# A change to a kernel

A Trainium2 kernel in raw Bass. Each change is traced through the code before it is run; then its result is given, and at the end why.

## The inputs

From the reference program:

~~~python
D_MODEL = 1024
BATCH = 1
SEQ = 512
DEPTH = 2
CHUNK = 64
MEM_LEN = 256
Q_BLOCK = 128
RMS_EPS = 1e-6
NEG_INF = -1e30
FOX_HEAD_DIM = 64
FOX_HEADS = (D_MODEL // 2) // FOX_HEAD_DIM
DIFF_QK_DIM = 64
DIFF_V_DIM = 2 * DIFF_QK_DIM
DIFF_HEADS = (D_MODEL // 2) // DIFF_V_DIM
ATTN_IN_WIDTH = 3 * FOX_HEADS * FOX_HEAD_DIM + FOX_HEADS + DIFF_HEADS * (4 * DIFF_QK_DIM + DIFF_V_DIM)
MLSTM_HEADS = 4
MLSTM_V_DIM = D_MODEL // MLSTM_HEADS
MLSTM_QK_DIM = MLSTM_V_DIM // 2
MLSTM_CONV = 4
MLSTM_IN_WIDTH = 2 * MLSTM_HEADS * MLSTM_QK_DIM + 2 * MLSTM_HEADS * MLSTM_V_DIM + 2 * MLSTM_HEADS
XATTN_HEADS = 4
XATTN_HEAD_DIM = D_MODEL // XATTN_HEADS
D_FF = 256 * math.ceil(8 * D_MODEL / 3 / 256)
FFN_CONV = 3
N_EVEN = (DEPTH + 1) // 2
N_ODD = DEPTH // 2
DEPTH_2 = 1
A_WIDTH = D_MODEL // 2
A_HEAD = 64
A_HEADS = A_WIDTH // A_HEAD
A_DECAY_RANK = 64
A_ICLR_RANK = 64
A_GATE_RANK = 128
GN_EPS = 64e-5
B_WIDTH = D_MODEL // 2
B_BLOCKS = 8
B_BLOCK = B_WIDTH // B_BLOCKS
def setup_inputs(seed=0):
    out = dict(first_inputs(seed))
    for name, value in second_inputs(seed + 1).items():
        if name != "x":
            out[name + "_2"] = value
    return out
def setup_inputs(seed=0):
    import zlib
    import numpy as np
    out = dict(_drawn_inputs(seed))
    spreads = {}
    factors = {'xattn_norm': 8.0,
     'mem_norm': 3.641,
     'diff_lk1': 4.104,
     'diff_lq2': 4.137,
     'mlstm_b_i': 62.53,
     'mlstm_head_norm': 3.059,
     'w2_2': 2.888,
     'a0_2': 3.747,
     'lnx_g_2': 8.0,
     'lnx_b_2': 18.074,
     'b_rgate_2': 26.23,
     'b_igate_2': 6.768,
     'b_rg_2': 8.49,
     'b_re_2': 10.85,
     'g_final_2': 9.606,
     'conv_b_2': 2.695,
     'g_ffn_2': 2.857,
     'b_ada_f_2': 3.122}
    for name, (base, spread) in spreads.items():
        noise = np.random.default_rng([zlib.crc32(name.encode()), seed]).standard_normal(out[name].shape)
        drawn = base * np.exp(spread * noise) if base else spread * noise
        out[name] = __import__('jax').numpy.asarray(drawn.astype(out[name].dtype))
    for name, factor in factors.items():
        out[name] = (out[name] * factor).astype(out[name].dtype)
    return out
~~~

## The kernel

This version passes the check below. Parts that the changes do not touch are left out, as marked.

~~~python
import math
from contextlib import ExitStack
import concourse.bass as bass
import numpy as np
from concourse import mybir
ACT = mybir.ActivationFunctionType
ALU = mybir.AluOpType
AX = mybir.AxisListType
F32 = mybir.dt.float32
F32R = mybir.dt.float32r
I32 = mybir.dt.int32
P = 128
T = 512
D = 1024
KT = D // P
# ... lines 16 to 47 left out
class WeightRing:
    def __init__(self, slots, slots_r, ready):
        self.slots, self.slots_r, self.ready, self.loads = slots, slots_r, ready, [0] * len(slots)
class Units:
    def __init__(self, ring, ap):
        self.ring, self.ap = ring, ap
        self.n, self.per, _, self.width = ap.shape
# ... lines 55 to 59 left out
    def load(self, sp, i, s):
        sp.dma_start(self.ring.slots[s][:, 0:self.width], self.ap[i, s]).then_inc(self.ring.ready[s], 16)
    def wait(self, pe, i, s):
        pe.wait_ge(self.ring.ready[s], 16 * (self.base[s] + 1) + 16 * i)
    def tile(self, s, k, m, w):
        return self.ring.slots[s][:, k * w + m * P:k * w + (m + 1) * P]
    def rows(self, s, k, w, c0, c1):
        return self.ring.slots[s][:, k * w + c0:k * w + c1]
# ... lines 68 to 73 left out
class Own:
    def __init__(self, eng, sem, i=0, per=0):
        self.eng, self.sem, self.base, self.n = eng, sem, i * per, 0
# ... lines 77 to 79 left out
    def wait(self):
        self.eng.wait_ge(self.sem, self.base + self.n)
class Core:
# ... lines 83 to 118 left out
    def clear(self, numbers):
        numbers = sorted(numbers)
        first = numbers[0]
        for a, b in zip(numbers, numbers[1:] + [None]):
            if b != a + 1:
                self.nc.gpsimd.sem_clear(range(first, a + 1))
                first = b
    def stage(self, ctx, tag):
        nc = self.nc
        sem = lambda name: self.flag(ctx, name)
        sb = lambda name, shape, dt=F32: ctx.enter_context(nc.sbuf_tensor(f"{tag}_{name}", shape, dt))
        return sem, sb
    def col(self, name, j=0, rows=P):
        c = self.where[name] + j
        return self.vecs[0:rows, c:c + 1]
    def cols(self, name, n, rows=P):
        c = self.where[name]
        return self.vecs[0:rows, c:c + n]
    def col_at(self, name, j, rows=P):
        return self.vecs[0:rows, bass.ds(j + self.where[name], 1)]
class Split:
    def __init__(self, hi, lo):
        self.hi, self.lo = hi, lo
    def cut(self, a, b):
        return Split(self.hi[:, a:b], self.lo[:, a:b])
def split_products(nc, out, left, right, first, last):
    nc.tensor.matmul(out, left.hi, right.hi, start=first, stop=False)
    nc.tensor.matmul(out, left.hi, right.lo, start=False, stop=False)
    return nc.tensor.matmul(out, left.lo, right.hi, start=False, stop=last)
def split_xn(g, lo):
    return [Split(g.xn_r[:, k, :], lo[1][:, k, :]) for k in range(KT)]
class Norm:
    def __init__(self, g, ctx, gain, shift=None, out=None, lo=None, early=False):
# ... lines 152 to 163 left out
        self.lo = None if lo is None else lo[0]
        if lo is not None:
            self.rounded, self.split_dve, self.split_pool = (g.flag(ctx, n) for n in ("rounded", "split_dve", "split_pool"))
            self.split = split_xn(g, lo)
# ... lines 168 to 183 left out
    def scalar_rest(self, act):
        g = self.g
        if self.lo is not None:
            for k in range(KT):
                act.wait_ge(self.scaled, k + 1)
                g.nc.scalar.activation(self.split[k].hi, self.lo[:, k, :], ACT.Copy).then_inc(self.rounded, 1)
# ... lines 190 to 212 left out
    def vector(self, dve):
# ... lines 214 to 218 left out
        if self.lo is not None:
            for k in range(KT):
                g.nc.vector.scalar_tensor_tensor(self.lo[:, k, :], g.x[:, k, :], self.gain[:, k:k + 1], self.rstd[:, :],
                                                 ALU.mult, ALU.mult).then_inc(self.scaled, 1)
                if k % 2:
                    dve.wait_ge(self.rounded, k)
                    g.nc.vector.tensor_tensor(self.split[k - 1].lo, self.lo[:, k - 1, :], self.split[k - 1].hi,
                                              ALU.subtract).then_inc(self.split_dve, 1)
# ... lines 227 to 230 left out
    def gpsimd(self, pool):
        for k in range(1, KT, 2):
            pool.wait_ge(self.rounded, k + 1)
            self.g.nc.gpsimd.tensor_tensor(self.split[k].lo, self.lo[:, k, :], self.split[k].hi, ALU.subtract).then_inc(self.split_pool, 1)
    def wait_tile(self, eng, k):
        eng.wait_ge((self.split_dve, self.split_pool)[k % 2], k // 2 + 1)
    def wait(self, eng):
        if self.lo is not None:
            eng.wait_ge(self.split_dve, KT // 2)
            eng.wait_ge(self.split_pool, KT // 2)
        else:
            eng.wait_ge(self.xn_ready, KT)
# ... lines 243 to 258 left out
def stage_setup(g, coming):
    nc = g.nc
    with ExitStack() as ctx:
# ... lines 262 to 266 left out
        step = g.flag(ctx, "step")
# ... lines 268 to 279 left out
        def _(pool):
            for t, value in ((g.ident, 0.0), (g.mean_all, 1.0 / D), (g.mean_256, 1.0 / 256), (g.mean_128, 1.0 / 128),
                             (g.ones, 1.0), (g.head_sum, 0.0), (g.causal, 0.0), (g.causal_T, 0.0), (g.chunked, 0.0)):
                nc.gpsimd.memset(t[:, :], value).then_inc(made, 1)
            for j, value in enumerate((RMS_EPS, 1e-12, 64e-5)):
# ... lines 285 to 311 left out
            nc.scalar.activation(g.std[:, :], g.bank[7][:, :], ACT.Sqrt, bias=g.eps[:, 0:1]).then_inc(std_ready, 1)
            act.wait_ge(dots_summed, 1)
            nc.scalar.activation(lam[:, :], g.bank[1][:, 0:2], ACT.Exp).then_inc(dots_exp, 1)
        @block.tensor
        def _(pe):
            pe.wait_ge(filled, 1)
            for k in range(KT):
                pe.wait_ge(squared, k + 1)
                nc.tensor.matmul(g.bank[7][:, :], g.mean_all[:, :], g.square[:, k % 2, :],
                                 start=(k == 0), stop=(k == KT - 1)).then_inc(summed, 1)
            pe.wait_ge(dots, 2)
            nc.tensor.matmul(g.bank[1][:, 0:2], g.ones[:, :], prod[:, :], start=True, stop=True).then_inc(dots_summed, 1)
        @block.vector
        def _(dve):
            dve.wait_ge(vecs_in, 16)
            for j in range(2):
                nc.vector.tensor_tensor(prod[:, j:j + 1], g.col("diff_l", 2 * j), g.col("diff_l", 2 * j + 1),
                                        ALU.mult).then_inc(dots, 1)
            own = Own(dve, step)
            dve.wait_ge(std_ready, 1)
            own.did(nc.vector.reciprocal(g.rstd[:, :], g.std[:, :]))
            dve.wait_ge(dots_exp, 1)
            own.did(nc.vector.scalar_tensor_tensor(g.neg_lam[:, :], lam[:, 1:2], -LAMBDA_INIT, lam[:, 0:1],
                                                   ALU.add, ALU.subtract))
def stage_dense_residual(g, units, coming, src, gate=None, columns=None):
    nc = g.nc
    units.begin()
    rounds = units.n
    with ExitStack() as ctx:
        sem, sb = g.stage(ctx, f"dense{units.base[0]}")
        w_rounded, s_rounded, w_split, s_split, used, done, read, passed = (
            sem(n) for n in ("w_rounded", "s_rounded", "w_split", "s_split", "used", "product_done", "bank_read", "passed"))
# ... lines 344 to 350 stand in the diff
                    k = 2 * i + b
                    step(i, b, k, slice(k, k + 1) if isinstance(i, int) else bass.ds(k, 1))
            both(0)
            if between:
                between(eng)
            with eng.Fori(1, rounds - 1) as i:
# ... lines 357 to 364 stand in the diff
                for b in range(2):
                    sp.wait_ge(w_split, 2 * i + b - 1)
                    units.load(sp, i, b)
                    for s in more[2 * b:2 * b + 2]:
                        beside.load(sp, i, s)
            if beside:
                places = range(beside.PLACES)
                beside.first_loads(sp)
                with sp.Fori(1, beside.rounds) as i:
                    both(i, places)
                for i in range(beside.rounds, rounds):
                    both(i, places[0:beside.n - beside.PLACES * i])
            else:
                with sp.Fori(1, rounds) as i:
                    both(i)
            sp.wait_ge(w_split, 2 * rounds)
# ... lines 381 to 412 stand in the diff
                if not last:
                    mm.then_inc(used, 1)
            steps(pe, step)
        @block.vector
        def _(dve):
            def step(i, b, k, tile):
                dve.wait_ge(s_rounded, k + 1)
# ... lines 420 to 425 stand in the diff
            for m in range(KT):
                dve.wait_ge(done, m + 1)
                here = g.x[:, m, :]
                if gate is None:
                    nc.vector.tensor_tensor(here, g.bank[m][:, :], here, ALU.add).then_inc(read, 1)
                else:
                    nc.vector.scalar_tensor_tensor(here, g.bank[m][:, :], gate[:, m:m + 1], here, ALU.mult, ALU.add).then_inc(read, 1)
            if beside:
                beside.end(dve)
FOX_UNITS = tuple(range(DIFF_HEADS, DIFF_HEADS + FOX_PAIRS))
UNITS = FOX_PAIRS + DIFF_HEADS
LOGITS = ((6, 0, ((3, 0),)), (7, 1, ((3, 0),)), (3, 0, ((2, 0), (0, 384))), (4, 1, ((2, 0), (0, 384))),
          (5, 0, ((1, 0),)), (2, 1, ((1, 0),)))
NLOG = len(LOGITS)
LOGITS_READ = {bank: n + 1 for n, (bank, _, _) in enumerate(LOGITS)}
PROJECTED = (3, 4, 5)
TURN_EVEN, TURN_ODD, VALUES, V_TURNED, HEAD_MEAN = 0, 1, 0, 1, 7
BLOCKS = (3, 2, 1, 0)
def stage_attention(g, units, coming):
    nc = g.nc
    units.begin()
    scale = HALF ** -0.5
    maps = [2 if u in FOX_UNITS else 1 for u in range(UNITS)]
    groups = [4 * sum(maps[:u]) for u in range(UNITS + 1)]
    heads_before = lambda u: min(u, DIFF_HEADS)
    place = lambda u: u - DIFF_HEADS if u in FOX_UNITS else FOX_PAIRS + u
    STARTS = (0, 32, 64, 96)
    K = STARTS[-1] + FOX_HEADS
    ROWS = (slice(0, 32 + FOX_HEADS), slice(HALF, K))
    with ExitStack() as ctx:
        sem, sb = g.stage(ctx, "attention")
# ... lines 457 to 460 left out
        values_done, mixed, step = sem("values_done"), sem("mixed"), sem("step")
# ... lines 462 to 467 left out
        w_rounded, w_split, passed = sem("w_rounded"), sem("w_split"), sem("passed")
        norm = Norm(g, ctx, g.cols("mix_norm0", KT), lo=two_names(nc, ctx, "attention_xn_lo", [P, KT, T]), early=True)
# ... lines 470 to 499 left out
        def _(pe):
            def project(u, j, tiles=range(KT)):
                if u == 0:
                    pe.wait_ge(w_split, j + 1)
                else:
                    if j == 0:
                        pe.wait_ge(w_split, u + 3)
# ... lines 507 to 512 left out
            def logits(u):
# ... lines 514 to 517 left out
                for one, two in zip(LOGITS[0::2], LOGITS[1::2]):
                    if one[0] == PROJECTED[2]:
                        pe.wait_ge(vT_ready, u + 1)
                    for n, (qb, c) in enumerate(one[2]):
                        keys = (qb + 1) * P
                        for bank, m, _ in (one, two):
                            half = slice(m * HALF, (m + 1) * HALF)
# ... lines 525 to 535 left out
            def values(u):
                for turned in (turned_even, turned_odd):
                    pe.wait_ge(turned, groups[u + 1] // 2)
                for kb in range(TT):
                    for m in range(maps[u]):
                        own = slice(m * HALF, (m + 1) * HALF) if u in FOX_UNITS else slice(0, P)
# ... lines 542 to 549 left out
            def turn(u, m):
# ... lines 551 to 553 left out
                for n, qb in enumerate(BLOCKS):
# ... lines 555 to 610 left out
        def _(act):
            def round_weights(u):
                units.wait(act, u // 2, u % 2)
                nc.scalar.activation(w[u % 2].hi, whole[u % 2], ACT.Copy).then_inc(w_rounded, 1)
            def read_queries(u):
                act.wait_ge(proj_done, 3 * u + 1)
                nc.scalar.activation(qT[:, :], g.bank[PROJECTED[0]][:, :], ACT.Copy, scale=scale).then_inc(q_ready, 1)
            def read_values(u):
                act.wait_ge(proj_done, 3 * u + 3)
                nc.scalar.activation(vT[:, :], g.bank[PROJECTED[2]][:, :], ACT.Copy).then_inc(vT_ready, 1)
            def exponentials(u):
                for j, (bank, m, places) in enumerate(LOGITS):
# ... lines 623 to 628 left out
            def turned(u, m):
                for n, qb in ((0, 3), (2, 1)):
                    act.wait_ge(turned_done, groups[u] + 4 * m + n + 1)
                    nc.scalar.activation(probs_T[:, m, 0:qb + 1, qb * P:(qb + 1) * P],
                                         g.bank[TURN_EVEN][:, 0:(qb + 1) * P].rearrange("p (a b) -> p a b", b=P),
                                         ACT.Copy).then_inc(turned_even, 1)
            def read_mixed(u):
                act.wait_ge(values_done, u + 1)
                nc.scalar.activation(g.mix[:, place(u), :], g.bank[VALUES][:, :], ACT.Copy).then_inc(mixed, 1)
# ... lines 638 to 645 left out
            nc.scalar.activation(w_forget.hi, g.cols("w_forget", KT * FOX_HEADS), ACT.Copy).then_inc(forget_rounded, 1)
            units.wait(act, 0, 0)
            nc.scalar.activation(first_part(w[0].hi, 0), first_part(whole[0], 0), ACT.Copy).then_inc(w_rounded, 1)
            norm.scalar_rest(act)
            for j in range(1, 3):
                nc.scalar.activation(first_part(w[0].hi, j), first_part(whole[0], j), ACT.Copy).then_inc(w_rounded, 1)
            act.wait_ge(mem_summed, 1)
            nc.scalar.activation(g.square[:, 1, 0:MEM], g.bank[0][:, 0:MEM], ACT.Sqrt, bias=g.eps[:, 0:1]).then_inc(mem_std, 1)
            for t, t_r in ((g.ident, eye_r), (g.causal, causal_r), (g.chunked, chunked_r)):
                mask = nc.scalar.activation(t_r[:, :], t[:, :], ACT.Copy)
# ... lines 656 to 662 left out
            nc.scalar.activation(F_r[:, :], g.bank[0][0:K, :], ACT.Copy).then_inc(sums_rounded, 1)
# ... lines 664 to 681 left out
        def _(pool):
            def rest(u):
                pool.wait_ge(w_rounded, u + 3)
                pool.sem_inc(passed, 1)
                nc.gpsimd.tensor_tensor(w[u % 2].lo, whole[u % 2], w[u % 2].hi, ALU.subtract).then_inc(w_split, 1)
            def first_rest(j):
                pool.wait_ge(w_rounded, j + 1)
                nc.gpsimd.tensor_tensor(first_part(w[0].lo, j), first_part(whole[0], j), first_part(w[0].hi, j), ALU.subtract)\
                  .then_inc(w_split, 1)
# ... lines 691 to 693 left out
            nc.gpsimd.tensor_tensor(w_forget.lo, g.cols("w_forget", KT * FOX_HEADS), w_forget.hi, ALU.subtract).then_inc(forget_split, 1)
# ... lines 695 to 705 left out
        def _(dve):
# ... lines 707 to 714 left out
            nc.vector.tensor_scalar(z[:, :], g.bank[6][0:FOX_HEADS, :], g.col("fox_bf", rows=FOX_HEADS), None, ALU.add).then_inc(gate_read, 1)
# ... lines 716 to 729 left out
            def split_sums():
                dve.wait_ge(sums_rounded, 1)
                for first in STARTS[1::2]:
                    low = slice(first, first + FOX_HEADS)
                    nc.vector.tensor_tensor(F_r[low, :], g.bank[0][low, :], F_r[low, :], ALU.subtract).then_inc(forget_ready, 1)
# ... lines 735 to 737 left out
            def maxima(u):
                for j, (bank, m, places) in enumerate(LOGITS):
# ... lines 740 to 789 left out
def stage_cross_attention(g, units, coming, layer):
    nc = g.nc
    units.begin()
    HD = D // X_HEADS
    KEY, VALUE, QUERY = range(3)
    scale = HD ** -0.5
    with ExitStack() as ctx:
        sem, sb = g.stage(ctx, f"cross{layer}")
        norm = Norm(g, ctx, g.cols(f"xattn_norm{layer}", KT), lo=two_names(nc, ctx, f"xattn{layer}_xn_lo", [P, KT, T]))
        mem_scaled, mem_rounded, mem_split = (sem(n) for n in ("mem_scaled", "mem_rounded", "mem_split"))
        w_rounded, w_split = [[sem(f"w_{what}{s}") for s in range(3)] for what in ("rounded", "split")]
        proj_done, q_ready, k_ready, v_ready, passed = (sem(n) for n in ("proj_done", "q_ready", "k_ready", "v_ready", "passed"))
# ... lines 802 to 815 left out
        def heads(eng, step):
            with eng.Fori(0, last - 1) as i:
# ... lines 818 to 829 left out
        def _(pe):
            def keys_values(i, first=False):
                keys(i)
                values(i, first)
            def keys(i):
                pe.wait_ge(w_split[KEY], i + 1)
# ... lines 836 to 840 left out
            def values(i, first=False):
                pe.wait_ge(w_split[VALUE], i + 1)
                if not first:
# ... lines 844 to 849 left out
            def queries(i, first=False):
                pe.wait_ge(w_split[QUERY], i + 1)
                for m in range(2):
                    for k in range(KT):
                        c = k * HD + m * P
                        if first and m == 0:
# ... lines 856 to 858 left out
            def step(i, later):
                pe.wait_ge(q_ready, 2 * i + 2)
                pe.wait_ge(k_ready, i + 1)
                pe.wait_ge(mixed, 2 * i + 1)
                for b in range(2):
                    for j in range(2):
                        qb = 2 * b + j
                        for m in range(2):
                            mm = nc.tensor.matmul(g.bank[4 + b][:, j * MEM:(j + 1) * MEM], qT[:, m, qb * P:(qb + 1) * P],
                                                  kT[:, m, :], start=(m == 0), stop=(m == 1))
                    mm.then_inc(logits_done, 1)
                if later:
                    keys_values(i + 1)
                    queries(i + 1)
                pe.wait_ge(p_ready, i + 1)
                for t in range(2):
                    for qb in range(TT):
                        mm = nc.tensor.transpose(g.bank[6 + t][:, qb * P:(qb + 1) * P], probs[:, qb, t * P:(t + 1) * P], g.ident[:, :])
                    mm.then_inc(turned_done, 1)
                pe.wait_ge(pT_ready, 2 * i + 2)
                pe.wait_ge(v_ready, i + 1)
                for m in range(2):
                    for t in range(2):
                        mm = nc.tensor.matmul(g.bank[4 + m][:, :], v[:, t, m * P:(m + 1) * P], probs_T[:, t, :],
                                              start=(t == 0), stop=(t == 1))
                    mm.then_inc(values_done, 1)
            pe.sem_inc(mixed, 1)
# ... lines 886 to 889 left out
            values(0, first=True)
            queries(0, first=True)
            heads(pe, step)
        @block.scalar
        def _(act):
            def round_weights(i, s):
                units.wait(act, i, s)
                nc.scalar.activation(w[s].hi, whole[s], ACT.Copy).then_inc(w_rounded[s], 1)
            def read_queries(i):
                for m in range(2):
                    act.wait_ge(proj_done, 4 * i + m + 3)
                    nc.scalar.activation(qT[:, m, :], g.bank[m][:, :], ACT.Copy, scale=scale).then_inc(q_ready, 1)
            def step(i, later):
                for b in range(2):
                    act.wait_ge(max_done, 2 * i + b + 1)
                    for j in range(2):
                        qb = 2 * b + j
                        e = nc.scalar.activation(probs[:, qb, :], g.bank[4 + b][:, j * MEM:(j + 1) * MEM], ACT.Exp,
                                                 bias=neg_max[:, qb:qb + 1], accum_out=total[:, qb:qb + 1])
                    e.then_inc(exp_done, 1)
                if later:
                    round_weights(i + 1, QUERY)
                    if later == 2:
                        round_weights(i + 2, KEY)
                        round_weights(i + 2, VALUE)
                    read_queries(i + 1)
                for m in range(2):
                    act.wait_ge(values_done, 2 * i + m + 1)
                    nc.scalar.activation(g.mix[:, bass.ds(2 * i + m, 1), :], g.bank[4 + m][:, :], ACT.Copy).then_inc(mixed, 1)
            round_weights(0, KEY)
            for k in range(KT):
                act.wait_ge(mem_scaled, k + 1)
                nc.scalar.activation(mem[k].hi, mem_lo[:, k, :], ACT.Copy).then_inc(mem_rounded, 1)
# ... lines 923 to 932 left out
        def _(pool):
            def rest(i, s):
                pool.wait_ge(w_rounded[s], i + 1)
                pool.sem_inc(passed, 1)
                nc.gpsimd.tensor_tensor(w[s].lo, whole[s], w[s].hi, ALU.subtract).then_inc(w_split[s], 1)
# ... lines 938 to 944 left out
        def _(dve):
            def rest(i):
                dve.wait_ge(w_rounded[QUERY], i + 1)
                nc.vector.tensor_tensor(w[QUERY].lo, whole[QUERY], w[QUERY].hi, ALU.subtract).then_inc(w_split[QUERY], 1)
# ... lines 949 to 954 left out
            def step(i, later):
                for b in range(2):
                    dve.wait_ge(logits_done, 2 * i + b + 1)
                    nc.vector.tensor_reduce(neg_max[:, 2 * b:2 * b + 2], g.bank[4 + b][:, :].rearrange("p (a b) -> p a b", b=MEM),
                                            AX.X, ALU.max, negate=True).then_inc(max_done, 1)
                dve.wait_ge(exp_done, 2 * i + 2)
                nc.vector.reciprocal(inv[:, :], total[:, :]).then_inc(inv_ready, 1)
                dve.wait_ge(inv_ready, i + 1)
                for qb in range(TT):
                    p = nc.vector.tensor_scalar(probs[:, qb, :], probs[:, qb, :], inv[:, qb:qb + 1], None, ALU.mult)
                p.then_inc(p_ready, 1)
                if later:
                    rest(i + 1)
                    read_keys(i + 1)
                for t in range(2):
                    dve.wait_ge(turned_done, 2 * i + t + 1)
                    nc.vector.tensor_copy(probs_T[:, t, :], g.bank[6 + t][:, :]).then_inc(pT_ready, 1)
                if later:
                    dve.wait_ge(values_done, 2 * i + 2)
                    read_values(i + 1)
# ... lines 975 to 977 left out
            for k in range(KT):
                dve.wait_ge(mem_rounded, k + 1)
                nc.vector.tensor_tensor(mem[k].lo, mem_lo[:, k, :], mem[k].hi, ALU.subtract).then_inc(mem_split, 1)
# ... lines 981 to 985 left out
def stage_ffn_up(g, units, coming, layer, h):
# ... lines 987 to 989 left out
    with ExitStack() as ctx:
        sem, sb = g.stage(ctx, f"up{layer}")
        y = sb("y", [P, 4, T])
        norm = Norm(g, ctx, g.cols(f"ffn_norm{layer}", KT), lo=two_names(nc, ctx, f"up{layer}_xn_lo", [P, KT, T]))
        done, now_done, tap1_done, conv_done, gelu_done, h_done = (
            sem(n) for n in ("product_done", "now_done", "tap1_done", "conv_done", "gelu_done", "h_done"))
        w_rounded, w_split, passed = (sem(n) for n in ("w_rounded", "w_split", "passed"))
# ... lines 997 to 1002 left out
        def _(sp):
            with sp.Fori(1, units.n) as i:
                for s in range(2):
                    sp.wait_ge(w_split, 2 * i + s - 1)
                    units.load(sp, i, s)
            sp.wait_ge(w_split, 2 * units.n)
            first_loads(sp, coming)
        @block.tensor
        def _(pe):
            norm.tensor(pe)
            with pe.Fori(0, units.n) as i:
                for b in range(4):
                    if b % 2 == 0:
                        pe.wait_ge(w_split, 2 * i + b // 2 + 1)
# ... lines 1017 to 1024 left out
        def _(act):
            act.sem_inc(h_done, 1)
            def round_weights(i, s):
                units.wait(act, i, s)
                nc.scalar.activation(w[s].hi, units.rows(s, 0, KT * W, 0, KT * W), ACT.Copy).then_inc(w_rounded, 1)
# ... lines 1030 to 1049 left out
        def _(pool):
            def rest(i, s):
                pool.wait_ge(w_rounded, 2 * i + s + 1)
                pool.sem_inc(passed, 1)
                nc.gpsimd.tensor_tensor(w[s].lo, units.rows(s, 0, KT * W, 0, KT * W), w[s].hi, ALU.subtract).then_inc(w_split, 1)
# ... lines 1055 to 1061 left out
        def _(dve):
            dve.sem_inc(conv_done, 4)
# ... lines 1064 to 1077 left out
def stage_mlstm(g, units, coming):
    nc = g.nc
    units.begin()
    H, VD, W = ML_HEADS, 2 * P, 2 * P
    scale = P ** -0.5
    with ExitStack() as ctx:
        sem, sb = g.stage(ctx, "mlstm")
        norm = Norm(g, ctx, g.cols("mix_norm1", KT), lo=two_names(nc, ctx, "mlstm_xn_lo", [P, KT, T]))
        w_rounded, w_split = [[sem(f"w_{what}{s}") for s in range(3)] for what in ("rounded", "split")]
        gate_rounded, gate_split, passed = (sem(n) for n in ("gate_rounded", "gate_split", "passed"))
# ... lines 1088 to 1093 left out
        squared, mean_done, std_ready, mixed, step = (sem(n) for n in ("head_squared", "mean_done", "head_std", "mixed", "step"))
        ig, G, top = sb("ig", [H, T]), sb("G", [H, T]), sb("top", [H, T])
        em = sb("em", [H, T])
        rows = sb("rows", [H, 2, T])
# ... lines 1098 to 1121 left out
        def _(pe):
            pe.sem_inc(h_ready, 1)
            pe.sem_inc(std_ready, 1)
            pe.sem_inc(p_ready, 1)
# ... lines 1126 to 1134 left out
            def head(i, first):
                pe.wait_ge(h_ready, 2 * i + 1)
                for j in range(2):
                    if j == 0:
                        pe.wait_ge(w_split[0], i + 1)
# ... lines 1140 to 1143 left out
                pe.wait_ge(w_split[1], i + 1)
# ... lines 1145 to 1157 left out
                pe.wait_ge(w_split[2], i + 1)
# ... lines 1159 to 1194 left out
        def _(act):
            act.sem_inc(mixed, 1)
            def round_weights(i, s):
                units.wait(act, i, s)
                nc.scalar.activation(w[s].hi, whole[s], ACT.Copy).then_inc(w_rounded[s], 1)
            nc.scalar.activation(w_gates.hi, g.cols("w_gates", KT * 2 * H), ACT.Copy).then_inc(gate_rounded, 1)
# ... lines 1201 to 1243 left out
        def _(pool):
            def rest(i, s):
                pool.wait_ge(w_rounded[s], i + 1)
                pool.sem_inc(passed, 1)
                nc.gpsimd.tensor_tensor(w[s].lo, whole[s], w[s].hi, ALU.subtract).then_inc(w_split[s], 1)
            pool.wait_ge(gate_rounded, 1)
            nc.gpsimd.tensor_tensor(w_gates.lo, g.cols("w_gates", KT * 2 * H), w_gates.hi, ALU.subtract).then_inc(gate_split, 1)
# ... lines 1251 to 1258 left out
        def _(dve):
# ... lines 1260 to 1276 left out
            nc.vector.tensor_tensor(G[:, :], ig[:, :], F, ALU.subtract).then_inc(G_ready, 1)
# ... lines 1278 to 1280 left out
            nc.vector.scalar_tensor_tensor(z, top[:, :], -1.0, F, ALU.mult, ALU.subtract).then_inc(neg_m_ready, 1)
# ... lines 1282 to 1347 left out
class Modulation:
    PLACES = 3
    def __init__(self, g, ctx, first, n):
        sem, sb = g.stage(ctx, f"modulation{first}")
        self.g, self.first, self.n, self.ap = g, first, n, g.A["modulation"]
        self.c_in, self.silu_ready, self.used, self.step = (sem(name) for name in ("c_in", "silu_ready", "weighed", "modulation_step"))
        self.ready = [sem(f"rows_ready{s}") for s in range(self.PLACES)]
        self.rounds = n // self.PLACES
        pair = lambda t, s: t[:, 2 * s:2 * s + 2, :].rearrange("p a n -> p (a n)")
        self.rows = [pair(g.mix, s) for s in range(self.PLACES)]
        self.c, self.product = pair(g.xn, 0), pair(g.xn, 1)
    def first_loads(self, sp):
        sp.dma_start(self.c, self.g.A["c_row"]).then_inc(self.c_in, 16)
        for s in range(self.PLACES):
            sp.dma_start(self.rows[s], self.ap[self.first + s]).then_inc(self.ready[s], 16)
    def load(self, sp, i, s):
        sp.wait_ge(self.used, self.PLACES * i + s - self.PLACES + 1)
        column = self.ap[bass.ds(self.PLACES * i + s + self.first, 1)]
        sp.dma_start(self.rows[s], column.rearrange("a p n -> (a p) n")).then_inc(self.ready[s], 16)
# ... lines 1367 to 1369 left out
    def vector(self, dve):
        g = self.g
        dve.wait_ge(self.silu_ready, 1)
        for j in range(self.n):
            dve.wait_ge(self.ready[j % self.PLACES], 16 * (j // self.PLACES) + 16)
            if j > 0:
                dve.wait_ge(self.used, j)
            g.nc.vector.scalar_tensor_tensor(self.product, self.rows[j % self.PLACES], 1.0, self.c, ALU.mult, ALU.mult,
                                             accum_out=g.mod[:, self.first + j:self.first + j + 1]).then_inc(self.used, 1)
# ... lines 1379 to 1404 left out
def stage_recurrent_in(g, rec, units, coming):
# ... lines 1406 to 1408 left out
    with ExitStack() as ctx:
        sem, sb = g.stage(ctx, "recurrent_in")
# ... lines 1411 to 1416 left out
        x_rounded, x_split, w_rounded, w_split, passed = (sem(n) for n in ("x_rounded", "x_split", "w_rounded", "w_split", "passed"))
        done, now_done, free, keep_ready, step = (sem(n) for n in ("product_done", "now_done", "bank_free", "keep_ready", "step"))
# ... lines 1419 to 1424 left out
        def _(sp):
            with sp.Fori(1, units.n) as i:
                for s in range(2):
                    sp.wait_ge(w_split, 2 * i + s - 1)
                    units.load(sp, i, s)
            sp.wait_ge(w_split, 2 * units.n)
            first_loads(sp, coming)
        @block.tensor
        def _(pe):
            norm.tensor(pe)
            with pe.Fori(0, units.n) as i:
                for b in range(4):
                    if b % 2 == 0:
                        pe.wait_ge(w_split, 2 * i + b // 2 + 1)
# ... lines 1439 to 1446 left out
        def _(act):
            def round_weights(i, s):
                units.wait(act, i, s)
                nc.scalar.activation(w[s].hi, whole[s], ACT.Copy).then_inc(w_rounded, 1)
# ... lines 1451 to 1454 left out
            for k in range(KT):
                act.wait_ge(norm.xn_ready, k + 1)
                nc.scalar.activation(xn[k].hi, g.xn[:, k, :], ACT.Copy).then_inc(x_rounded, 1)
# ... lines 1458 to 1478 left out
        def _(pool):
            def rest(i, s):
                pool.wait_ge(w_rounded, 2 * i + s + 1)
                pool.sem_inc(passed, 1)
                nc.gpsimd.tensor_tensor(w[s].lo, whole[s], w[s].hi, ALU.subtract).then_inc(w_split, 1)
# ... lines 1484 to 1487 left out
        def _(dve):
            nc.vector.tensor_scalar(rec.keep[:, :], g.cols("mu_rkv", 3 * AT), -1.0, 1.0, ALU.mult, ALU.add).then_inc(keep_ready, 1)
            nc.vector.scalar_tensor_tensor(small[0], lam, -1.0, lam, ALU.mult, ALU.max).then_inc(lam_abs, 1)
            dve.sem_inc(free, 4)
            norm.vector(dve)
            for k in range(KT):
                dve.wait_ge(x_rounded, k + 1)
                nc.vector.tensor_tensor(xn[k].lo, g.xn[:, k, :], xn[k].hi, ALU.subtract).then_inc(x_split, 1)
# ... lines 1496 to 1532 left out
def stage_recurrent_gates(g, rec, rw, units):
# ... lines 1534 to 1539 left out
    with ExitStack() as ctx:
        sem, sb = g.stage(ctx, "recurrent_gates")
# ... lines 1542 to 1545 left out
        squared, summed, sums_root, inv_ready, inv_wide, ones_ready, rates_ready, step = (
            sem(n) for n in ("squared", "summed", "sums_root", "inv_ready", "inv_wide", "ones_ready", "rates_ready", "step"))
# ... lines 1548 to 1562 left out
        def _(pe):
# ... lines 1564 to 1571 left out
            def up(n):
                _, _, weights, source, _, _ = ups[n]
# ... lines 1574 to 1577 left out
                nc.tensor.matmul(g.bank[RING[n % len(RING)]][:, :], weights, source, start=True, stop=True).then_inc(up_done, 1)
# ... lines 1579 to 1602 left out
            for m in range(AT):
                rows = slice(32 * m, 32 * m + 32)
                nc.tensor.matmul(g.bank[WIDE[m]][:, :], rec.to_heads[rows, :], inv[rows, :], start=True, stop=True).then_inc(inv_wide, 1)
# ... lines 1606 to 1644 left out
        def _(dve):
# ... lines 1646 to 1651 left out
            nc.vector.tensor_tensor(now_w[:, :, 0:P], now_w[:, :, 0:P], before_w[:, :, 0:P], ALU.subtract).then_inc(weights_scaled, 1)
# ... lines 1653 to 1659 left out
            nc.vector.tensor_tensor(now_w[:, :, P:W], now_w[:, :, P:W], before_w[:, :, P:W], ALU.subtract).then_inc(weights_scaled, 1)
# ... lines 1661 to 1697 left out
def stage_rwkv_chunks(g, rec, rw):
# ... lines 1699 to 1705 left out
    with ExitStack() as ctx:
        sem, sb = g.stage(ctx, "chunks")
# ... lines 1708 to 1740 left out
        s_added, s_ready, passed = sem("s_added"), sem("s_ready"), sem("passed")
# ... lines 1742 to 1751 left out
        def _(act):
            with act.Fori(0, ROUNDS) as i:
# ... lines 1754 to 1759 left out
                for p, w in enumerate(chunks):
                    act.wait_ge(w.pairs_done, 4 * i + 3)
                    nc.scalar.activation(w.bk.rearrange("p a b n -> p (a b n)"), g.bank[(2, 7)[p]][:, :], ACT.Copy).then_inc(w.tokens_read, 1)
                    act.wait_ge(w.pairs_done, 4 * i + 4)
                    nc.scalar.activation(w.vs, wide(3), ACT.Copy).then_inc(w.tokens_read, 1)
                for l in range(1, LEVELS):
                    for w in chunks:
                        act.wait_ge(w.w_done, LEVELS * i + l + 1)
                        nc.scalar.activation(w.Wt, wide(w.w_bank), ACT.Copy).then_inc(w.w_ready, 1)
                for p, w in enumerate(chunks):
                    act.wait_ge(w.rhs_done, i + 1)
                    nc.scalar.activation(w.rhs, wide(7), ACT.Copy).then_inc(w.rhs_ready, 1)
                    act.wait_ge(w.u_done, i + 1)
                    nc.scalar.activation(w.U, wide(4), ACT.Copy).then_inc(w.u_ready, 1)
                    act.wait_ge(w.y_done, i + 2)
                    nc.scalar.activation(now(rw.y, i, p), wide((5, 3)[p]), ACT.Copy).then_inc(w.y_ready, 1)
# ... lines 1776 to 1788 left out
        def _(dve):
            nc.vector.memset(S[0][:, :, :], 0.0).then_inc(s_added, 1)
            dve.sem_inc(s_ready, 1)
            for w in chunks:
                dve.sem_inc(w.y_done, 1)
                dve.sem_inc(w.y_ready, 1)
            with dve.Fori(0, ROUNDS) as i:
                for p, w in enumerate(chunks):
                    dve.wait_ge(s_ready, 2 * i + p)
                    nc.vector.tensor_tensor(w.dl, now(rw.L, i, p), now(rec.ell, i, p), ALU.subtract).then_inc(w.diff_ready, 1)
# ... lines 1799 to 1832 left out
        def _(pe):
# ... lines 1834 to 1838 left out
            with pe.Fori(0, ROUNDS) as i:
                for w in chunks:
                    pe.wait_ge(w.y_ready, i + 1)
                for p, w in enumerate(chunks):
# ... lines 1843 to 1845 left out
                    pe.sem_inc(passed, 1)
                    for j, left in enumerate((w.bt, w.kt)):
                        if p == 1:
                            pe.wait_ge(chunks[0].pairs_read, 2 * i + j + 1)
                            pe.sem_inc(passed, 1)
# ... lines 1851 to 1858 left out
                    if p == 1:
                        pe.wait_ge(chunks[0].tokens_read, 2 * i + 2)
                        pe.sem_inc(passed, 1)
                    product(3, lambda h, n: w.vt[h, n, :], lambda h, n: g.ident[h, h]).then_inc(w.pairs_done, 1)
                for p, w in enumerate(chunks):
# ... lines 1864 to 1867 left out
                    pe.sem_inc(passed, 1)
                    product(w.w_bank, lambda h, n: w.al[h, 0, n, :], lambda h, n: eye[h, :]).then_inc(w.w_done, 1)
                for l in range(1, LEVELS):
                    for w in chunks:
                        pe.wait_ge(w.level_ready, LEVELS * i + l + 1)
                        pe.wait_ge(w.inverse_step, steps * i + 2 * l)
                        pe.sem_inc(passed, 1)
                        product(w.w_bank, lambda h, n: w.al[h, l, n, :], lambda h, n: w.M[h, n, :]).then_inc(w.w_done, 1)
                    for w in chunks:
                        pe.wait_ge(w.w_ready, (LEVELS - 1) * i + l)
                        pe.sem_inc(passed, 1)
# ... lines 1879 to 1881 left out
                for p, w in enumerate(chunks):
# ... lines 1883 to 1885 left out
                    pe.sem_inc(passed, 1)
# ... lines 1887 to 1894 left out
                    pe.sem_inc(passed, 1)
                    product(4, lambda h, n: w.MT[h, n, :], lambda h, n: w.rhs[h, n, :]).then_inc(w.u_done, 1)
                    pe.wait_ge(w.u_ready, i + 1)
                    pe.sem_inc(passed, 1)
# ... lines 1899 to 1911 left out
def stage_rwkv_finish(g, rec, rw, coming):
# ... lines 1913 to 1915 left out
    with ExitStack() as ctx:
        sem, sb = g.stage(ctx, "finish")
        rk_ready, bonus_done, mean_done, centred, squared, var_done, std_ready, inv_ready, inv_wide, step = (
            sem(n) for n in ("rk_ready", "bonus_done", "mean_done", "centred", "squared", "var_done", "std_ready", "inv_ready", "inv_wide", "step"))
# ... lines 1920 to 1957 left out
        def _(pe):
# ... lines 1959 to 1969 left out
            for m in range(AT):
                rows = slice(32 * m, 32 * m + 32)
                nc.tensor.matmul(g.bank[WIDE[m]][:, :], rec.to_heads[rows, :], inv[rows, :], start=True, stop=True).then_inc(inv_wide, 1)
def stage_merge(g, units, coming, merged):
# ... lines 1974 to 1976 left out
    with ExitStack() as ctx:
        sem, sb = g.stage(ctx, "merge")
        done, gated, read, merged_done, step = (sem(n) for n in ("product_done", "gated", "read", "merged_done", "step"))
        sig = sb("sig", [P, 4, T])
        x_rounded, x_split, passed = sem("x_rounded"), sem("x_split"), sem("passed")
        w_rounded, w_split = [sem(f"w_rounded{s}") for s in range(3)], [sem(f"w_split{s}") for s in range(3)]
# ... lines 1983 to 1998 left out
        def _(pe):
            pe.sem_inc(gated, 1)
            pe.sem_inc(read, 1)
            with pe.Fori(0, units.n) as i:
                pe.wait_ge(gated, 4 * i + 1)
                for b in range(4):
                    if b % 2 == 0:
                        pe.wait_ge(w_split[b // 2], i + 1)
# ... lines 2007 to 2012 left out
                pe.wait_ge(w_split[2], i + 1)
# ... lines 2014 to 2023 left out
        def _(act):
            act.sem_inc(merged_done, 1)
            def round_weights(i, s):
                units.wait(act, i, s)
                nc.scalar.activation(w[s].hi, whole[s], ACT.Copy).then_inc(w_rounded[s], 1)
            def step(i, later):
                act.wait_ge(merged_done, 2 * i + 1)
                for b in range(4):
                    act.wait_ge(done, 8 * i + b + 1)
                    nc.scalar.activation(sig[:, b, :], g.bank[b][:, :], ACT.Sigmoid).then_inc(gated, 1)
                    if b == 1:
                        round_weights(i, 2)
                    if b % 2 == 1 and later:
                        round_weights(i + 1, b // 2)
            round_weights(0, 0)
            for j, (x, halves) in enumerate(inputs):
                nc.scalar.activation(halves.hi, x, ACT.Copy).then_inc(x_rounded, 1)
# ... lines 2041 to 2076 left out
        sem = lambda name: ctx.enter_context(nc.semaphore(f"moe_{name}"))
# ... lines 2078 to 2082 left out
        self.rows = dram("moe_rows", T)
# ... lines 2084 to 2099 left out
def stage_router(g, moe):
    nc = g.nc
    LOGITS = GROUPS + EXPERTS
    with ExitStack() as ctx:
        sem, sb = g.stage(ctx, "router")
        norm = Norm(g, ctx, g.gains[:, 1, :], g.mod[:, 24:24 + KT])
        turned, row_read, stored, logits_done, step, to_exp, exp_done = (
            sem(n) for n in ("turned", "row_read", "stored", "logits_done", "step", "to_exp", "exp_done"))
# ... lines 2108 to 2110 left out
        rows = g.mix[:, :, :].rearrange("p (t h) n -> p t (h n)", h=2)
        logits = sb("logits", [P, TT, LOGITS])
        top, first, total = sb("top", [P, TT]), sb("first", [P, TT]), sb("total", [P, TT])
# ... lines 2114 to 2132 left out
        which = sb("which", [P, MORE])
# ... lines 2134 to 2282 left out
def stage_experts(g, moe, out_ap):
# ... lines 2284 to 2287 left out
    with ExitStack() as ctx:
        sem, sb = g.stage(ctx, "experts")
        cleared, passed = sem("cleared"), sem("passed")
# ... lines 2291 to 2296 left out
        rows = [t.rearrange("p a n -> p (a n)") for t in (g.mix[:, 0:2, :], g.mix[:, 2:4, :], g.square[:, :, :], g.stds[:, :, :])]
# ... lines 2298 to 2611 left out
def lay_out_second(v, a, table):
# ... lines 2613 to 2630 left out
    first = by_partition(side(v["w1_2"][0], v["a1_2"][0], v["g1_2"][0]))
# ... lines 2632 to 2707 left out
~~~

## The check

Each version is built for the chip and then run in the instruction-level simulator with its race detector on. The run must end, and the outputs must be finite and agree with the reference within bounds. A version can fail by a data race, a semaphore race, a deadlock, NaN or inf, wrong values, a read of memory that it has not written, or a refusal by the build. The simulator fills memory that was never written with NaN and refuses most reads of bytes that still belong to an earlier tile. The race detector takes semaphore waits and drains, with what follows from them, as order. Queue order serves between TensorE's matmuls and transposes, except in the row-tile case below; on another engine it does not order a compute instruction's write after an earlier compute instruction's read, whatever the distance. It also counts as data races, when nothing orders them, two engines on one PSUM bank and 32-partition quadrant, reads included; two matmuls from different row tiles of one tiling mode into one bank and quadrant; and two Pool instructions in which different Q7 cores both read or both write the same 16 partitions, the cores being counted from each operand's start partition. A wait on an engine's compute instruction covers its earlier compute instructions. Most reads of SBUF or PSUM bytes last written under another tensor's name are refused, padding included.

## Change 1, to the kernel above

~~~diff
--- before.py
+++ after.py
@@ -344,7 +344,11 @@
         w = [Split(sb(f"w_hi{b}", [P, D], F32R), sb(f"w_lo{b}", [P, D], F32R)) for b in range(2)]
         s = [Split(sb(f"s_hi{b}", [P, T], F32R), sb(f"s_lo{b}", [P, T], F32R)) for b in range(2)]
         beside = Modulation(g, ctx, *columns) if columns else None
+        w_first, w_first_rounded = sem("w_first"), sem("w_first_rounded")
+        PIECES = ((0, 2 * P), (2 * P, D))
         block = ctx.enter_context(nc.Block())
+        def source(tile):
+            return src[:, tile, :].rearrange("p a n -> p (a n)")
         def steps(eng, step, between=None):
             def both(i):
                 for b in range(2):
@@ -357,8 +361,7 @@
                 both(i)
             both(rounds - 1)
         def rest_of_source(eng, b, tile):
-            eng.tensor_tensor(s[b].lo[:, :], src[:, tile, :].rearrange("p a n -> p (a n)"), s[b].hi[:, :],
-                              ALU.subtract).then_inc(s_split, 1)
+            eng.tensor_tensor(s[b].lo[:, :], source(tile), s[b].hi[:, :], ALU.subtract).then_inc(s_split, 1)
         @block.sync
         def _(sp):
             def both(i, more=()):
@@ -381,32 +384,57 @@
             first_loads(sp, coming)
         @block.scalar
         def _(act):
+            def round_source(b, tile):
+                nc.scalar.activation(s[b].hi[:, :], source(tile), ACT.Copy).then_inc(s_rounded, 1)
             def step(i, b, k, tile):
                 if not isinstance(i, int) or i > 0:
                     act.wait_ge(used, k - 1)
-                units.wait(act, i, b)
-                nc.scalar.activation(w[b].hi[:, :], units.rows(b, 0, D, 0, D), ACT.Copy).then_inc(w_rounded, 1)
-                nc.scalar.activation(s[b].hi[:, :], src[:, tile, :].rearrange("p a n -> p (a n)"), ACT.Copy).then_inc(s_rounded, 1)
+                if isinstance(i, int) and k == 0:
+                    round_source(b, tile)
+                    units.wait(act, i, b)
+                    for c0, c1 in PIECES:
+                        nc.scalar.activation(w[b].hi[:, c0:c1], units.rows(b, 0, D, c0, c1), ACT.Copy).then_inc(w_first_rounded, 1)
+                    act.sem_inc(w_rounded, 1)
+                elif beside:
+                    round_source(b, tile)
+                    units.wait(act, i, b)
+                    nc.scalar.activation(w[b].hi[:, :], units.rows(b, 0, D, 0, D), ACT.Copy).then_inc(w_rounded, 1)
+                else:
+                    units.wait(act, i, b)
+                    nc.scalar.activation(w[b].hi[:, :], units.rows(b, 0, D, 0, D), ACT.Copy).then_inc(w_rounded, 1)
+                    round_source(b, tile)
             steps(act, step, beside.scalar if beside else None)
         @block.gpsimd
         def _(pool):
             def step(i, b, k, tile):
-                pool.wait_ge(w_rounded, k + 1)
-                pool.sem_inc(passed, 1)
-                nc.gpsimd.tensor_tensor(w[b].lo[:, :], units.rows(b, 0, D, 0, D), w[b].hi[:, :], ALU.subtract).then_inc(w_split, 1)
-                if beside:
+                first = isinstance(i, int) and k == 0
+                if beside and not first:
                     pool.wait_ge(s_rounded, k + 1)
                     pool.sem_inc(passed, 1)
                     rest_of_source(nc.gpsimd, b, tile)
+                if first:
+                    for n, (c0, c1) in enumerate(PIECES):
+                        pool.wait_ge(w_first_rounded, n + 1)
+                        nc.gpsimd.tensor_tensor(w[b].lo[:, c0:c1], units.rows(b, 0, D, c0, c1), w[b].hi[:, c0:c1],
+                                                ALU.subtract).then_inc(w_first, 1)
+                    pool.wait_ge(w_first, len(PIECES))
+                    pool.sem_inc(w_split, 1)
+                else:
+                    pool.wait_ge(w_rounded, k + 1)
+                    pool.sem_inc(passed, 1)
+                    nc.gpsimd.tensor_tensor(w[b].lo[:, :], units.rows(b, 0, D, 0, D), w[b].hi[:, :], ALU.subtract).then_inc(w_split, 1)
             steps(pool, step)
         @block.tensor
         def _(pe):
             def step(i, b, k, tile):
                 first = isinstance(i, int) and k == 0
                 last = isinstance(i, int) and k == 2 * rounds - 1
-                pe.wait_ge(w_split, k + 1)
                 pe.wait_ge(s_split, k + 1)
+                if not first:
+                    pe.wait_ge(w_split, k + 1)
                 for m in range(KT):
+                    if first and m * P in (c0 for c0, _ in PIECES):
+                        pe.wait_ge(w_first, [c0 for c0, _ in PIECES].index(m * P) + 1)
                     mm = split_products(nc, g.bank[m][:, :], w[b].cut(m * P, (m + 1) * P), Split(s[b].hi[:, :], s[b].lo[:, :]), first, last)
                     if last:
                         mm.then_inc(done, 1)
@@ -420,6 +448,7 @@
                 dve.sem_inc(passed, 1)
                 rest_of_source(nc.vector, b, tile)
             if beside:
+                step(0, 0, 0, slice(0, 1))
                 beside.vector(dve)
             else:
                 steps(dve, step)
~~~

### Trace

1. The hunks in order.
 - Setup: two new semaphores, `w_first` and `w_first_rounded`. `PIECES` is (0, 256) and (256, 1024). `source(tile)` names the flattened view of `src`.
 - `rest_of_source`: same operands, now through `source`.
 - ACT: k = 0 rounds the source first, then the weights in two pieces on `w_first_rounded`, then `act.sem_inc(w_rounded, 1)`. With `beside`, later steps also round the source first. Without it the old order stays.
 - Pool: k = 0 makes `w[0].lo` in two pieces on `w_first`, waits for 2, then `pool.sem_inc(w_split, 1)`. With `beside`, Pool skips the source remainder at k = 0 and does it before the weights for k ≥ 1.
 - PE: waits `s_split` first. At k = 0 it waits `w_first` at m = 0 and m = 2 in place of `w_split`.
 - DVE: with `beside`, a new `step(0, 0, 0, slice(0, 1))` before `beside.vector(dve)`.

2. Do the pieces cover the weights? Each `w[0].hi` and `w[0].lo` is [P, D], 1024 columns. The pieces are 256 and 768 wide and abut. `units.rows(b, 0, D, c0, c1)` is `slots[0][:, c0:c1]`, the same columns as before. PE's tiles m = 0, 1 read columns 0:256 after `w_first >= 1`, and m = 2..7 read 256:1024 after `w_first >= 2`. The `.index(m * P)` values are 0 and 1, so the waits are 1 and 2. `hi` is covered as well: Pool's piece n starts after `w_first_rounded >= n + 1`, and its increment comes on completion.

3. Is `act.sem_inc(w_rounded, 1)` safe, being a sequencer increment that can fire before the activations end? The PSUM page of the Trainium skill warns that such an increment is no completion signal. Pool at k = 0 no longer waits on `w_rounded`, having `w_first_rounded` instead. The next wait is `pool.wait_ge(w_rounded, 2)` at k = 1, which needs this increment and the completion of the k = 1 activation, so the early one cannot stand in for it. For k = 2 the value 3 again needs every increment. This is sound.

4. Can `pool.sem_inc(w_split, 1)` free the slot too soon? SP's first reload is i = 1, b = 0: `sp.wait_ge(w_split, 1)`, then a write over slot 0. The readers of slot 0 are ACT's two activations and Pool's two subtractions. `pool.wait_ge(w_first, len(PIECES))` stands before the increment, so both subtractions are complete, and each had waited for its activation. Could the k = 1 increment of `w_split` meet that wait first? It is issued by Pool after the explicit one, so no. The final count stays 2 * rounds, which serves `sp.wait_ge(w_split, 2 * rounds)`.

5. Does the reordering in ACT make a cycle with `beside`? At k = 2, ACT waits `used >= 1`, rounds the source into `s[0].hi`, waits for the weights, and rounds them. Pool at k = 2 waits `s_rounded >= 3`, subtracts, then waits `w_rounded >= 3`. PE at k = 0 needs `s_split >= 1` and both pieces, none of which depends on k = 2. ACT's order, source then weights, agrees with Pool's. Nothing circular is visible. A middle step k = 4 reads the same: `used >= 3`, then source, then weights. The last step, k = 2 * rounds - 1, waits `used >= 2 * rounds - 2`, and PE increments `used` on every step but the last.

6. Are the buffers reused safely across k? `s[0].lo` is written by DVE at k = 0 and by Pool at k = 2. Pool waits `s_rounded >= 3`, which ACT raises only after `used >= 1`, that is after PE has finished k = 0. If PE's k = 0 truly follows DVE's write, the write-after-write is ordered too. That condition rests on PE's wait on `s_split`, taken next.

7. Who increments `s_split` when `beside` is set? DVE at k = 0, through `rest_of_source(nc.vector, b, tile)`, and Pool for each k ≥ 1, through `rest_of_source(nc.gpsimd, b, tile)`. Before the change Pool made all of them in this variant, in queue order. Now PE's first wait is `pe.wait_ge(s_split, 1)`. Can Pool's k = 1 increment arrive before DVE's k = 0 increment?
 - ACT at k = 0 rounds the source, `s_rounded` = 1, then rounds the two pieces.
 - ACT at k = 1 waits only where `i > 0`. With i = 0 there is no `used` wait at all, so it rounds tile 1 into `s[1].hi`, `s_rounded` = 2.
 - Pool at k = 0 waits `w_first_rounded` 1 and 2 and `w_first` 2. At k = 1 it waits `s_rounded >= 2`, subtracts into `s[1].lo`, and `s_split` rises by 1.
 - DVE waits `s_rounded >= 1`, subtracts into `s[0].lo`, and `s_split` rises by 1.

 No line among these makes Pool, or ACT on Pool's behalf, wait for DVE. PE's k = 0 step cannot order them either, since neither Pool nor ACT waits for `used` before k = 2.

8. Does timing rescue it? DVE usually needs one 512-column subtraction, while Pool has a whole 1024-column weight tile to finish first, so the simulated values will probably be right. Yet with DVE held back, `s_split` reaches 1 through Pool alone, and PE reads `s[0].lo` before its write. The wait for 1 can thus be met by either of two increments on unordered engines. The wait for 2 at k = 1 needs both and is fine, as are later ones, because Pool alone adds from there.

9. Without `beside`, DVE runs `steps(dve, step)` and makes every `s_split` increment, so that variant has no such mix. The fault needs a call with `columns`. The call sites are among the lines left out, but `Modulation`, with its `first` and `n`, is built here from `*columns`, and the branch has full support in SP, ACT and DVE.

10. The remaining items. The DVE operands are SBUF tensors of [P, 512], legal as in the other variant, and tile `slice(0, 1)` matches k = 0. The `passed` increments come from both engines, and no printed line in this stage waits on `passed`. DVE's step precedes `beside.vector`, which waits `silu_ready`; ACT raises that in `between`, after k = 1, and neither waits on DVE's step. No deadlock arises there.

11. Weighing: the piecewise weights, the two explicit increments and the ACT reordering hold up. The one fault is `s_split`, incremented by DVE for k = 0 and by Pool for k = 1 with no order between them while PE waits for 1. A missing order on the data in `s[0].lo` follows from the same gap, but the ambiguous wait is the direct form and should be what is reported. The forecast is a semaphore race in the dense residual stage with modulation beside it.

Verdict before the run: it fails with a semaphore race (chance of passing: 6 in 100).

### Result

The version failed with a semaphore race.

~~~text
SemaphoreRace: Pool (I-4495) increments semaphore 244:s_split from 1 to 2 and is not ordered after PE (I-4551)'s wait for it >= 1, which can be met by DVE (I-4724) (incremented it to 1) and also by this update: on hardware the wait may pass after either.
~~~

## Trying a fix

Step 7 found this: semaphore 244 is `s_split`, I-4724 DVE's k = 0 increment, I-4495 Pool's k = 1 increment, and I-4551 PE's wait for 1. Pool's increment needs an order after DVE's; one Pool wait, with `beside`, supplies it and keeps every count.

~~~diff
--- before.py
+++ after.py
@@ -420,4 +420,6 @@
                     pool.wait_ge(w_first, len(PIECES))
                     pool.sem_inc(w_split, 1)
+                    if beside:
+                        pool.wait_ge(s_split, 1)
                 else:
                     pool.wait_ge(w_rounded, k + 1)
~~~

Before Pool's first source subtraction only DVE can raise `s_split`, so the new wait places every Pool increment after the one that PE's wait for 1 counts. DVE's first step needs only `s_rounded >= 1` from ACT, which does not wait for Pool there, so no cycle appears. No count or tile changes. What remains is a fault in another stage or left-out line that this race hid; that seems unlikely. Chance of passing: 91 in 100.

The patched version passed the check.

The run confirms that Pool's `pool.wait_ge(s_split, 1)` removes the reported race and that the stage still ends with right values; the patched version was not run on a chip. The patch cures the fault and keeps every part of the change. It gives up one overlap: Pool's k = 1 source subtraction can no longer start before DVE's k = 0 one completes. The wait could also stand directly before that subtraction. The try says that Pool's increment needs an order after DVE's; an order after PE's wait for 1 would have satisfied the rule as well.

## Why change 1 failed

A wait must not be open to an increment ordered neither after it nor after those it counted; the message names the increment that has neither order. Before the change, Pool's queue protected the count with `beside` set. A chip could be harmed too (not run): by the code, if Pool's increment comes first, PE can multiply with `s[0].lo` before DVE has written it, and the wrong product can enter all eight banks.

The trace in hindsight. The forecast was right, and step 7 decided it. Step 8 is false where it says that the wait for 2 at k = 1 needs both increments and is fine. With DVE held back, Pool's k = 1 increment lets PE finish k = 0, `used` reaches 1, ACT rounds the k = 2 source, and Pool's k = 2 increment brings `s_split` to 2 without DVE. The wait for 3 at k = 2 can run one short in the same way. Step 9 rested on left-out call sites, and the message settles that a `beside` stage is built. Step 10 rested partly on the left-out body of `beside.scalar`. Step 8's guess that DVE usually comes first agrees with the message, where DVE raised the count to 1. The missing data order on `s[0].lo` in step 11 is closed in the patched version, since only DVE's increment can meet PE's first wait there.

To carry over. When a change moves one step's share of a counted semaphore to another engine, list who makes each increment, and for each wait check that every increment it does not count is ordered after the wait or after the increments that it counts.
